# A change to a kernel

A Trainium2 kernel in raw Bass. Each change is traced through the code before it is run; then its result is given, and at the end why.

## The inputs

From the reference program:

~~~python
D_MODEL = 1024
BATCH = 1
SEQ = 256
DEPTH = 1
DEC_BATCH = 8
DEC_SEQ = 4
PAST_LEN = 2048
PAGE_SIZE = 128
GDN_HEADS = 8
GDN_DK = 128
GDN_DV = 128
GDN_CONV = 4
GDN_CHUNK = 64
QK_W = GDN_HEADS * GDN_DK
V_W = GDN_HEADS * GDN_DV
QKV_W = 2 * QK_W + V_W
CONF_DIM = D_MODEL
CONF_WIDTH = 31
MEM_LEN = 256
XA_HEADS = 4
XA_DH = D_MODEL // XA_HEADS
N_EXPERTS = 32
TOP_K = 4
D_FF = D_MODEL
SWIGLU_ALPHA = 1.702
SWIGLU_LIMIT = 7.0
SPLITS = (QKV_W, QKV_W + V_W, QKV_W + V_W + GDN_HEADS, QKV_W + V_W + 2 * GDN_HEADS,
          QKV_W + V_W + 2 * GDN_HEADS + 2 * CONF_DIM)
N_IN = SPLITS[-1] + 2 * D_MODEL
kernel_name = "hybrid_gdn_conformer_memxattn_moe_step"
~~~

The reference program's inputs, by name, type and shape:

~~~text
x_prompt: float32 [1, 256, 1024]
x_sample: float32 [8, 4, 1024]
mem_prompt: float32 [1, 256, 1024]
state_gdn: float32 [1, 8, 8, 128, 128]
state_gdn_conv: float32 [1, 8, 3, 3072]
state_conf_conv: float32 [1, 8, 30, 1024]
cache_mem_k: float32 [1, 8, 256, 4, 256]
cache_mem_v: float32 [1, 8, 256, 4, 256]
norm_mix: float32 [1, 1024]
w_in: float32 [1, 1024, 8208]
gdn_conv_w: float32 [1, 4, 3072]
gdn_a_log: float32 [1, 8]
gdn_dt_bias: float32 [1, 8]
gdn_norm: float32 [1, 128]
gdn_o: float32 [1, 1024, 1024]
conf_conv_w: float32 [1, 31, 1024]
conf_conv_b: float32 [1, 1024]
conf_ln_g: float32 [1, 1024]
conf_ln_b: float32 [1, 1024]
conf_pw2: float32 [1, 1024, 1024]
conf_pw2_b: float32 [1, 1024]
w_out: float32 [1, 1024, 1024]
norm_xa: float32 [1, 1024]
norm_mem: float32 [1, 1024]
xa_q: float32 [1, 1024, 1024]
xa_kv: float32 [1, 1024, 2048]
xa_o: float32 [1, 1024, 1024]
norm_ffn: float32 [1, 1024]
router_w: float32 [1, 1024, 32]
router_b: float32 [1, 32]
moe_w1: float32 [1, 32, 1024, 2048]
moe_b1: float32 [1, 32, 2048]
moe_w2: float32 [1, 32, 1024, 1024]
moe_b2: float32 [1, 32, 1024]
norm_final: float32 [1024]
~~~

## The kernel

This version passes the check below. Parts that the changes do not touch are left out, as marked.

~~~python
from contextlib import ExitStack
import concourse.bass as bass
from concourse import mybir
F32 = mybir.dt.float32
I32 = mybir.dt.int32
BF16 = mybir.dt.bfloat16
ALU = mybir.AluOpType
ACT = mybir.ActivationFunctionType
AX = mybir.AxisListType.X
P = 128
D = 1024
KC = D // P
SEQ, NB, DT = 256, 8, 4
NS = NB * DT
T = SEQ + NS
TT = (T + P - 1) // P
TROWS = [P, P, NS]
# ... lines 18 to 27 left out
E, TOPK = 32, 4
FC = D // P
CAP = 64
LEVELS = 7
RING = 12
PCOL = 256
EPI = 12
def build(nc, d):
    with ExitStack() as ctx:
        def sb(name, shape, dt=F32):
            return ctx.enter_context(nc.sbuf_tensor(name, shape, dt))
        def sem(name):
            return ctx.enter_context(nc.semaphore(name))
        bank = [ctx.enter_context(nc.psum_tensor(f"bank{i}", [P, 512], F32)) for i in range(8)]
        ident = sb("ident", [P, P])
# ... lines 43 to 48 left out
        slot_id = sb("slot_id", [P, CAP])
# ... lines 50 to 56 left out
        ring = sb("ring", [P, RING, 2048])
        xT = sb("xT", [P, KC, T])
        hT = sb("hT", [P, KC, T])
        arena = sb("arena", [P, 19200])
        SC = sb("SC", [P, 3, T])
# ... lines 62 to 68 left out
        def at(off, *shape):
            n = 1
            for s in shape:
                n *= s
            v = arena[:, off:off + n]
            if len(shape) == 2:
                return v.rearrange("p (a b) -> p a b", a=shape[0])
            if len(shape) == 3:
                return v.rearrange("p (a b c) -> p a b c", a=shape[0], b=shape[1])
            return v
# ... lines 79 to 125 left out
        PRE = len(pieces)
# ... lines 127 to 130 left out
        w_here = [sem(f"w_here{i}") for i in range(RING)]
        w_free = sem("w_free")
        ld_x, ld_par, ld_conf, ld_gdn, ld_small = [sem(f"ld_{n}") for n in ("x", "par", "conf", "gdn", "small")]
        ld_mem, ld_state, masks_made, pads_made, tr_done, proj_done = [
            sem(n) for n in ["ld_mem", "ld_state", "masks_made", "pads_made", "tr_done", "proj_done"]]
        sq_made, sq_used, root_in, root_made, norm_made, act_self = [
            sem(n) for n in ["sq_made", "sq_used", "root_in", "root_made", "norm_made", "act_self"]]
        dve_self, pool_self, sig_made, acc_made, ab_done, ab_dve = [
            sem(n) for n in ["dve_self", "pool_self", "sig_made", "acc_made", "ab_done", "ab_dve"]]
        ab_act, g_pe, g_dve, g_act, g_pool, st_out = [
            sem(n) for n in ["ab_act", "g_pe", "g_dve", "g_act", "g_pool", "st_out"]]
        stores, conf_tail_made, gdn_tail_made, conf_s_made, conf_made, conv_made = [
            sem(n) for n in ["stores", "conf_tail_made", "gdn_tail_made", "conf_s_made", "conf_made", "conv_made"]]
        mean_done, mean_read, centred, scaled, silu_made, st_conf_rows = [
            sem(n) for n in ["mean_done", "mean_read", "centred", "scaled", "silu_made", "st_conf_rows"]]
        st_gdn_rows, l2_read, l2_root, gl_made, banks_clear, gc_done = [
            sem(n) for n in ["st_gdn_rows", "l2_read", "l2_root", "gl_made", "banks_clear", "gc_done"]]
        gc_read, unit_made, o_made, scores_done, max_made, exp_made = [
            sem(n) for n in ["gc_read", "unit_made", "o_made", "scores_done", "max_made", "exp_made"]]
        probs_made, pt_done, pt_made, xo_done, xo_made, s_scores = [
# ... lines 151 to 170 stand in the diff
        def chain(eng, s):
            n = {}
            def link(ins, signal=None, value=None, wait=True, lag=0):
                to = s if signal is None else signal
                n[to.name] = n.get(to.name, 0) + 1
                ins.then_inc(to, 1)
                if wait:
                    eng.wait_ge(to, n[to.name] - lag if value is None else value)
# ... lines 179 to 216 left out
        def job_ready(eng, j):
            eng.wait_ge(proj_done, j + 1)
        def job_left(eng, j):
            eng.wait_ge(proj_free[j % 4], j // 4 + 1)
# ... lines 221 to 257 left out
        def half(off, *shape):
            n = 1
            for x in shape:
                n *= x
            v = arena[:, off:off + (n + 1) // 2].bitcast(BF16)[:, 0:n]
            if len(shape) == 2:
                return v.rearrange("p (a b) -> p a b", a=shape[0])
            return v
        def high(ap):
            n = ap.shape[-1]
            return ap.bitcast(BF16)[:, 1:2 * n:2]
# ... lines 269 to 277 left out
        pT_hi, pT_lo = half(1344, 2, P), half(1472, 2, P)
        v_lo = [half(2048 + 1024 * i, 2 * D) for i in range(2)]
        tok_hi, tok_lo = half(0, TT, D), half(1536, TT, D)
        logits, gates_, chosen, ties, run_a, run_b, place = [at(3072 + 96 * i, TT, E) for i in range(7)]
        top = at(3744, TT, 8)
        need = at(3768, 3)
# ... lines 284 to 302 stand in the diff
        y_rows = at(0, TT, D)
        sg_reader = ([(proj_free[j % 4], j // 4 + 1) for j in [J_GLU + 4 * (c // 2) + c % 2 for c in range(KC)]]
                     + [(z_made, c + 1) for c in range(KC)]
# ... lines 306 to 314 stand in the diff
        def w_slot(i):
            return (PRE + i) % RING
        def w_count(i):
            return 16 * ((PRE + i) // RING + 1)
        def flat3(ap):
            return ap.rearrange("p k n -> p (k n)")
# ... lines 321 to 323 left out
        def bank_rows(eng, n, rows):
            eng.wait_ge(tr_done, n + 1)
# ... lines 326 to 337 left out
        def step(eng, s, steps, h, name):
            eng.wait_ge(s, len(steps) * h + steps.index(name) + 1)
# ... lines 340 to 354 left out
        def _(sp):
            for n, src in enumerate(pieces):
# ... lines 357 to 364 left out
                dst = ring[:, n % RING, :]
                sp.dma_start(dst.rearrange("p (k n) -> p k n", k=src.shape[1]), src).then_inc(w_here[n % RING], 16)
            w1 = d["moe_w1"][0].rearrange("e (k p) n -> p e k n", p=P)
            w2 = d["moe_w2"][0].rearrange("e (k p) n -> p e k n", p=P)
            def expert_in(e, ready):
                for i in range(EPI):
                    ready(i)
                    dst = ring[:, (PRE + i) % RING, :]
                    if i < KC:
                        sp.dma_start(dst, w1[:, e, i, :]).then_inc(w_here[(PRE + i) % RING], 16)
                    else:
                        f = 2 * (i - KC)
                        sp.dma_start(dst.rearrange("p (k n) -> p k n", k=2),
                                     w2[:, e, f:f + 2, :]).then_inc(w_here[(PRE + i) % RING], 16)
            expert_in(0, lambda i: sp.wait_ge(*piece_read(PRE + i - RING)))
            with sp.Fori(1, E) as e:
                expert_in(e, lambda i: sp.wait_ge(w_free, e * EPI - EPI + (i + 1)))
        @block.gpsimd
        def _(pool):
# ... lines 384 to 420 left out
            for j in range(CW):
                wj = []
                for lo, hi in ((0, KC),):
                    c0 = CWO + KC * j + (0 if KC * j < 124 else 4)
                    if KC * j < 124 < KC * j + KC:
                        half = 124 - KC * j
# ... lines 427 to 457 left out
            for h in range(H):
# ... lines 459 to 471 left out
                step(pool, g_pe, PE_STEPS, h, "sample")
                own(pool.tensor_tensor(states, states, G["eg"][:, 2, DT - 1:NS:DT].unsqueeze(2).to_broadcast((P, NB, P)),
                                       ALU.mult), decayed_states)
                if h + 1 < H:
# ... lines 476 to 487 stand in the diff
            tr = [0]
            def turn(srcs, rows=None, step_=None):
                n = tr[0]
                tr[0] += 1
# ... lines 492 to 506 left out
            def piece(n):
                pe.wait_ge(w_here[n % RING], 16 * (n // RING + 1))
# ... lines 509 to 588 left out
            def head_rows(h):
                pe.wait_ge(spread_made, h + 1)
                tiles(0, lambda t: gl_wide[:, t, :], lambda t: causal[:, t // 2, :], small=False)
                tiles(1, lambda t: beta_wide[:, t, :], lambda t: ident[:, :], small=False).then_inc(rows_done, 1)
# ... lines 593 to 776 left out
            for b in range(NB):
                n = NP_CACHE + NB + b
                piece(n)
                pe.wait_ge(v_lo_made, b + 1)
# ... lines 781 to 813 left out
            pe.wait_ge(gates_made, 1)
            for t in range(TT):
                last = tp(bank[0][0:E, P * t:P * t + TROWS[t]], gates_[0:TROWS[t], t, :], ident[0:TROWS[t], 0:TROWS[t]])
            last.then_inc(gates_T_done, 1)
            pe.wait_ge(tr_free[0], 38)
            pe.wait_ge(tr_free[1], 38)
            def w_wait(e, i):
                pe.wait_ge(w_here[w_slot(i)], e * 16 + w_count(i))
            pe.wait_ge(gates_T_made, 1)
            pe.wait_ge(ld_b2, 16)
            for c in range(KC):
# ... lines 825 to 873 stand in the diff
                    with pe.Fori(0, n) as j:
                        r = pe.snap(r0 + j)
                        pe.wait_ge(xg_evac, e + 1)
# ... lines 877 to 924 stand in the diff
            with pe.Fori(2, E - 1) as e:
                extra(e, False)
# ... lines 927 to 934 stand in the diff
                for half in range(2):
                    turn([(hT[:, 4 * half + i, tile_cols[t]], P) for i in range(4)])
        @block.scalar
        def _(act):
# ... lines 939 to 955 left out
            def read_bank(n, dst, shape, rows=P, w=512):
                act.wait_ge(tr_done, n + 1)
                A(dst, view(4 + n % 2, rows, w, shape), ACT.Copy).then_inc(tr_free[n % 2], 1)
# ... lines 959 to 979 left out
            act.dma_start(rbias[:, :], d["router_b"].to_broadcast((P, E))).then_inc(ld_small, 16)
            act.dma_start(abias[:, 0, :], d["gdn_dt_bias"].to_broadcast((P, H))).then_inc(ld_small, 16)
            act.dma_start(abias[:, 1, :], d["gdn_a_log"].to_broadcast((P, H))).then_inc(ld_small, 16)
# ... lines 983 to 991 left out
            def q_raw(c):
# ... lines 993 to 1000 left out
                A(gdn_tail[:, c, GM:GM + NB * GM].rearrange("p (b s) -> p b s", s=GM),
                  s4(proj_bank(j)[:, SEQ:T])[:, :, DT - GM:DT], ACT.Copy).then_inc(proj_free[j % 4], 1)
# ... lines 1003 to 1014 left out
            def z_in(c):
# ... lines 1016 to 1018 left out
                A(zs[:, c, :], proj_bank(j), ACT.Copy).then_inc(proj_free[j % 4], 1)
# ... lines 1020 to 1041 left out
            for i in range(16):
                j = J_GATE + i
                job_ready(act, j)
                g_ = gate_a if i < KC else gate_b
                A(g_[:, i % KC, :], proj_bank(j), ACT.Sigmoid).then_inc(proj_free[j % 4], 1)
# ... lines 1047 to 1065 left out
            for h in range(H):
# ... lines 1067 to 1075 left out
                A(flat("x"), bank[6][:, 0:w3], ACT.Copy).then_inc(g_act, 1)
                for l in range(1, LEVELS):
                    for c in "ab":
                        t_ = chain_tiles(c, l)
                        P_(f"y{c}{l}")
                        A(flat("y")[:, P * t_[0]:P * (t_[-1] + 1)], bank[Y_BANK[c]][:, P * t_[0]:P * (t_[-1] + 1)],
                          ACT.Copy).then_inc(g_act, 1)
                    if l == 2:
                        P_("w_s")
                        A(flat("nwt")[:, SEQ:T], bank[5][:, 3 * P:3 * P + NS], ACT.Copy, scale=-1.0).then_inc(g_act, 1)
                    if l == 4:
                        P_("sample")
                        A(w_q_s.rearrange("p b i s -> p (b i s)"), bank[4][:, 0:64], ACT.Copy).then_inc(g_act, 1)
                P_("w")
                A(flat("nwt")[:, P:2 * P], bank[6][:, 3 * P:4 * P], ACT.Copy, scale=-1.0).then_inc(g_act, 1)
                P_("s1")
                A(s_one, bank[7][:, P:2 * P], ACT.Copy).then_inc(g_act, 1)
# ... lines 1093 to 1104 left out
            for p_ in range(8):
                j = J_KV + p_
                job_ready(act, j)
                dst = (mem_k if p_ < 4 else mem_v)[:, :, PCOL * (p_ % 4):PCOL * (p_ % 4 + 1)]
# ... lines 1109 to 1115 left out
            for c in range(KC):
                j = J_XQ + c
                job_ready(act, j)
                A(xq[:, c, :], proj_bank(j), ACT.Copy).then_inc(proj_free[j % 4], 1)
            sc = XC ** -0.5 * P ** -0.5
            for u in range(2 * XH + 1):
# ... lines 1122 to 1133 left out
                if u:
# ... lines 1135 to 1137 left out
                    A(xo[:, XC * h:XC * h + XC, P * t:P * (t + 1)],
                      bank[v % 2][:, ML:2 * ML].rearrange("p (c n) -> p c n", c=XC), ACT.Copy).then_inc(xo_made, 1)
            act.wait_ge(s_scores, NB)
            A(probs[:, 0, :], bank[6][:, 0:ML], ACT.Copy).then_inc(sT_made, 1)
            u = 2 * XH
            act.wait_ge(max_made, u + 1)
            own(A(probs[:, 1, :], bank[7][:, 0:ML], ACT.Exp, bias=stat[:, u:u + 1], scale=sc,
                  accum_out=stat[:, 16 + u:17 + u]), exp_made)
            act.dma_start(b2_rows, d["moe_b2"][0]).then_inc(ld_b2, 16)
            act.wait_ge(v_used, NB)
            A(xo[:, :, SEQ:T], bank[5][:, 0:KC * NS].rearrange("p (c n) -> p c n", c=KC), ACT.Copy).then_inc(xo_made, 1)
            for j in range(J_XO + 4, J_XO + 8):
# ... lines 1150 to 1155 stand in the diff
                own(A(tok_hi[0:r, i // 2, 512:1024], bank[4 + i % 2][0:r, :], ACT.Copy), hi_made)
            act.wait_ge(max_made, 2 * XH + 2)
            own(A(gates_, gates_, ACT.Exp), exp_made)
            def extra(e, first):
                n, r0 = load_rounds(act, e)
# ... lines 1161 to 1193 stand in the diff
            A(flat3(xg_lo), bank[3][:, 0:KC * CAP], ACT.Copy).then_inc(xlo_evac, 1)
            for e in (0, 1):
                extra(e, e == 0)
                expert(e, e == 0, False)
            with act.Fori(2, E - 1) as e:
                extra(e, False)
                expert(e, False, False)
# ... lines 1201 to 1207 stand in the diff
            for i in (1, 3, 5):
                r = TROWS[i // 2]
                act.wait_ge(tr_done, 76 + i + 1)
                A(y_rows[0:r, i // 2, 512:1024], bank[4 + i % 2][0:r, :], ACT.Copy).then_inc(tr_free[1], 1)
# ... lines 1212 to 1221 left out
        def _(dve):
            own = chain(dve, dve_self)
            V = nc.vector
            tt, ts, stt, cp = V.tensor_tensor, V.tensor_scalar, V.scalar_tensor_tensor, V.tensor_copy
            sq, root, norm = [0], [0], [0]
            def norm_root(b, scale, eps, n=KC, cols_=T):
# ... lines 1228 to 1230 left out
                ts(SC[:, 2, 0:cols_], bank[b][:, 0:cols_], scale, eps, ALU.mult, ALU.add).then_inc(root_in, 1)
                dve.wait_ge(root_made, root[0])
                own(V.reciprocal(SC[:, 2, 0:cols_], SC[:, 2, 0:cols_]))
            def rms(src, gain, dst, b=6, cols_=T):
                norm_root(b, 1.0 / D, 1e-6, KC, cols_)
                norm[0] += 1
                for k in range(KC):
                    ins = stt(dst(k), src(k), vec(gain, k), SC[:, 2, 0:cols_], ALU.mult, ALU.mult)
# ... lines 1239 to 1271 left out
            for k in range(KC):
                own(tt(cvx[:, k, 0:T], cvx[:, k, 0:T], SC[:, 2, :], ALU.subtract), centred, wait=False)
# ... lines 1274 to 1296 left out
            for c in range(QC):
# ... lines 1298 to 1301 left out
                for i in range(1, GC):
# ... lines 1303 to 1305 left out
                    else:
                        own(stt(acs, gdn_hist[:, c, :, i:i + DT], gdn_w(i, c), acs, ALU.mult, ALU.add), acc_made, wait=False)
# ... lines 1308 to 1320 left out
            def l2(n0, count, scale, eps, spread_to):
# ... lines 1322 to 1327 left out
                ts(SC[0:count, 2, :], bank[6][0:count, 0:T], scale, eps, ALU.mult, ALU.add).then_inc(root_in, 1)
# ... lines 1329 to 1458 left out
            def values_low(b):
                n = NP_CACHE + NB + b
                dve.wait_ge(w_here[n % RING], 16 * (n // RING + 1))
                if b >= 2:
                    dve.wait_ge(v_used, b - 1)
                tt(v_lo[b % 2], ring[:, n % RING, :], high(ring[:, n % RING, :]), ALU.subtract).then_inc(v_lo_made, 1)
# ... lines 1465 to 1487 left out
            pT_sum = bank[6][:, 0:ML].rearrange("p (m n) -> p m n", m=2)
            own(cp(pT_hi, pT_sum))
            own(tt(pT_lo, pT_sum, pT_hi, ALU.subtract), pt_made)
            for b in range(2, NB):
# ... lines 1492 to 1497 stand in the diff
                own(cp(tok_hi[0:r, i // 2, 0:512], bank[4 + i % 2][0:r, :]))
                own(tt(tok_lo[0:r, i // 2, 0:512], bank[4 + i % 2][0:r, :], tok_hi[0:r, i // 2, 0:512], ALU.subtract),
                    tr_free[0], (70 + i) // 2 + 1)
                dve.wait_ge(hi_made, i // 2 + 1)
                own(tt(tok_lo[0:r, i // 2, 512:D], bank[5][0:r, :], tok_hi[0:r, i // 2, 512:D], ALU.subtract),
# ... lines 1503 to 1532 left out
            own(tt(gates_, gates_, chosen, ALU.mult))
            own(V.tensor_reduce(need, gates_, AX, ALU.add))
            own(V.reciprocal(need, need))
            own(tt(gates_, gates_, need.unsqueeze(2).to_broadcast((P, TT, E)), ALU.mult), gates_made)
            dve.wait_ge(gates_T_done, 1)
            own(cp(gates_T, bank[0][0:E, 0:T]), gates_T_made)
# ... lines 1539 to 1544 stand in the diff
                own(tt(place[0:r, t, :], bank[7][0:r, E * t:E * (t + 1)], chosen[0:r, t, :], ALU.mult))
                own(ts(place[0:r, t, :], place[0:r, t, :], -1.0, None, ALU.add))
            cnt = bank[7][0:1, E * TT:E * (TT + 1)]
            own(ts(rounds_f[:, 0, :], cnt, float(CAP), None, ALU.is_gt))
            for j in range(2, (T - 1) // CAP + 1):
                own(stt(rounds_f[:, 0, :], cnt, float(CAP * j), rounds_f[:, 0, :], ALU.is_gt, ALU.add))
            own(cp(rounds_f[:, 1, :], rounds_f[:, 0, :]))
            r_ = running(rounds_f[:, 1:2, :], rounds_f[:, 2:3, :], E, slice(0, 1))
            own(tt(rounds_f[:, 3:4, :], r_, rounds_f[:, 0:1, :], ALU.subtract))
            own(cp(rounds[:, 0, :], rounds_f[:, 0, :]))
            own(cp(rounds[:, 1, :], rounds_f[:, 3, :]), rounds_made)
# ... lines 1556 to 1571 stand in the diff
                link(ts(gate_, gate_, 7.0, None, ALU.min), first_sig)
                link(tt(l3, hb(1), bias1(e, 1), ALU.add))
# ... lines 1574 to 1588 stand in the diff
                        def link(ins, *_):
                            c0[0] += 1
                            ins.then_inc(ex_dve, 1)
# ... lines 1592 to 1639 stand in the diff
                    if s is None:
                        n[0] += 1
                        ins.then_inc(ex_self, 1)
                        dve.wait_ge(ex_self, at_ + n[0])
                    else:
# ... lines 1645 to 1676 stand in the diff
                extra(e, e == 0)
                expert(e, e == 0, False, e * N_E)
            with dve.Fori(2, E - 1) as e:
                extra(e, False)
# ... lines 1681 to 1690 stand in the diff
                dve.wait_ge(tr_done, 76 + i + 1)
                own(cp(y_rows[0:r, i // 2, 0:512], bank[4 + i % 2][0:r, :]), tr_free[0], (76 + i) // 2 + 1)
INS = ["x_prompt", "x_sample", "mem_prompt", "state_gdn", "state_gdn_conv", "state_conf_conv", "cache_mem_k",
       "cache_mem_v", "norm_mix", "w_in", "gdn_conv_w", "gdn_a_log", "gdn_dt_bias", "gdn_norm", "gdn_o",
# ... lines 1695 to 1714 left out
~~~

## The check

Each version is built for the chip and then run in the instruction-level simulator with its race detector on. The run must end, and the outputs must be finite and agree with the reference within bounds. A version can fail by a data race, a semaphore race, a deadlock, NaN or inf, wrong values, a read of memory that it has not written, or a refusal by the build. The simulator fills memory that was never written with NaN and refuses most reads of bytes that still belong to an earlier tile.

## Change 1, to the kernel above

~~~diff
--- before.py
+++ after.py
@@ -151,20 +151,20 @@
             sem(n) for n in ["probs_made", "pt_done", "pt_made", "xo_done", "xo_made", "s_scores"]]
         sT_made, v_used, logits_done, chosen_made, counts_done, rounds_made = [
             sem(n) for n in ["sT_made", "v_used", "logits_done", "chosen_made", "counts_done", "rounds_made"]]
-        p_made, pg_made, xg_done, xg_evac, gate_made, sigm_made = [
-            sem(n) for n in ["p_made", "pg_made", "xg_done", "xg_evac", "gate_made", "sigm_made"]]
-        act_made, ysb_made, yt_done, ytok_evac, cg_done, cg_evac = [
-            sem(n) for n in ["act_made", "ysb_made", "yt_done", "ytok_evac", "cg_done", "cg_evac"]]
+        p_made, xg_done, xg_evac, gate_made, sigm_made, act_made = [
+            sem(n) for n in ["p_made", "xg_done", "xg_evac", "gate_made", "sigm_made", "act_made"]]
         scat_done, scat_add, ex_self, ex_pe, ex_dve, ex_actv = [
             sem(n) for n in ["scat_done", "scat_add", "ex_self", "ex_pe", "ex_dve", "ex_actv"]]
-        lo_made, hi_made, gates_made, gates_T_done, gates_T_made, b2_done = [
-            sem(n) for n in ["lo_made", "hi_made", "gates_made", "gates_T_done", "gates_T_made", "b2_done"]]
-        b2_added, ld_b2, xlo_evac, yhi_evac, ylo_made, cgl_made = [
-            sem(n) for n in ["b2_added", "ld_b2", "xlo_evac", "yhi_evac", "ylo_made", "cgl_made"]]
+        lo_dve, lo_pool, hi_made, gates_made, gates_T_done, gates_T_made, b2_done = [
+            sem(n) for n in ["lo_dve", "lo_pool", "hi_made", "gates_made", "gates_T_done", "gates_T_made", "b2_done"]]
+        hot_made, turned, hot_T_made, gate_slot_made = [
+            sem(n) for n in ["hot_made", "turned", "hot_T_made", "gate_slot_made"]]
+        b2_added, ld_b2, xlo_evac, yhi_evac, ylo_made = [
+            sem(n) for n in ["b2_added", "ld_b2", "xlo_evac", "yhi_evac", "ylo_made"]]
         scores_rows, decay_in, decay_exp, xt_start = [sem(n) for n in ["scores_rows", "decay_in", "decay_exp", "xt_start"]]
         rows_done, kv_turned, spread_made, decayed_states, st_prompt = [
             sem(n) for n in ["rows_done", "kv_turned", "spread_made", "decayed_states", "st_prompt"]]
-        v_lo_made = sem("v_lo_made")
+        v_lo_made, tail_clear = sem("v_lo_made"), sem("tail_clear")
         z_made, l2_done, l2_inv = [sem(n) for n in ["z_made", "l2_done", "l2_inv"]]
         tr_free = [sem(f"tr_free{i}") for i in range(2)]
         proj_free = [sem(f"proj_free{i}") for i in range(4)]
@@ -284,19 +284,21 @@
         rounds_f = at(3776, 4, E)[0:1]
         ex_off = at(3904, E)
         ex_place = at(3936, TT)
-        xg_hi, xg_lo = half(4096, KC, CAP), half(4352, KC, CAP)
-        gate_, lin_, sig_ = at(4608, FC * CAP), at(5120, FC * CAP), at(5632, FC * CAP)
-        act_ = at(6144, FC, CAP)
-        y_hi, y_lo = half(6656, D)[0:CAP], half(7168, D)[0:CAP]
-        cg_hi, cg_lo = half(7680, T)[0:CAP], half(7824, T)[0:CAP]
-        onehot, pg = half(7968, TT, CAP), at(8064, TT, CAP)
-        ex_xg_hi, ex_xg_lo = half(8256, KC, CAP), half(8512, KC, CAP)
-        ex_act = at(8768, FC, CAP)
-        ex_y_hi, ex_y_lo = half(9280, D)[0:CAP], half(9792, D)[0:CAP]
-        ex_cg_hi, ex_cg_lo = half(10304, T)[0:CAP], half(10448, T)[0:CAP]
-        ex_onehot, ex_pg = half(10592, TT, CAP), at(10688, TT, CAP)
-        b2_rows = at(10880, D)[0:E]
-        gates_T = at(11904, T)[0:E]
+        ident_b, slot_pair = half(3940, P), at(4004, 2 * CAP)
+        gates_hl = half(4132, TT * E, 2)
+        hot_in, hot_out = half(4228, TT, CAP), half(4324, TT, 2 * CAP)
+        gate_sel, gate_parts, gate_slot = half(4516, TT, 2), at(4520, 2), at(4522, 1)
+        xg_hi, xg_lo = half(4608, KC, CAP), half(4864, KC, CAP)
+        gate_, lin_, sig_ = at(5120, FC * CAP), at(5632, FC * CAP), at(6144, FC * CAP)
+        act_ = at(6656, FC * CAP)
+        act_pair = half(6656, FC, 2 * CAP)
+        y_hi, y_lo = half(7168, D), half(7680, D)
+        hot_T = half(8192, T)
+        ex_xg, ex_act = at(8336, KC, CAP), at(8848, FC, CAP)
+        ex_y, ex_cg = at(9360, D)[0:CAP], at(10384, T)[0:CAP]
+        ex_onehot, ex_pg = half(10672, TT, CAP), at(10768, TT, CAP)
+        b2_rows = at(10960, D)[0:E]
+        gates_T = at(11984, T)[0:E]
         W_LO_ARENA = 6
         w_lo = [half(12544 + 1024 * i, 2 * D) for i in range(W_LO_ARENA)] + [
             hflat[:, 1024 * i:1024 * (i + 1)].bitcast(BF16) for i in range(KC - W_LO_ARENA)]
@@ -306,9 +308,33 @@
                      + [(silu_made, k + 1) for k in range(KC - 1)] + [(norm_made, 2)]
                      + [(conv_made, c + 1) for c in range(QC)])
         XPE = {"gather": 1, "hidden": 2, "gates": 3, "output": 4, "scatter": 5}
-        XDVE = {"onehot": 4, "xg": 9, "gate": 11, "act": 15, "cg": 16, "y": 18, "add": 19}
-        XACT = {"xg": 1, "sig": 2, "cg": 3, "y": 4}
-        XP, XD, XA = 4 + KC, 18 + KC, 4
+        XDVE = {"onehot": 2, "pg": 3, "xg": 5, "gate": 7, "act": 11, "cg": 12, "y": 14, "add": 15}
+        XACT = {"sig": 1}
+        XP, XD, XA = 4 + KC, 14 + KC, 1
+        def lo_slot(i):
+            return i if i < KC else i - KC
+        def lo_ready(eng, e, i):
+            if isinstance(e, int) and e == 0:
+                if i < KC:
+                    eng.wait_ge(lo_pool, i + 1)
+                elif i % 2:
+                    eng.wait_ge(lo_pool, KC + (i - KC) // 2 + 1)
+                else:
+                    eng.wait_ge(lo_dve, (i - KC) // 2 + 1)
+            elif i % 2:
+                eng.wait_ge(lo_pool, e * 6 + (4 + i // 2 + 1))
+            else:
+                eng.wait_ge(lo_dve, e * 6 + (i // 2 + 1 - 4))
+        def lo_free(eng, e, i):
+            if i >= KC:
+                eng.wait_ge(w_free, e * EPI + (i - KC + 1))
+            elif not (isinstance(e, int) and e == 0):
+                eng.wait_ge(w_free, e * EPI - EPI + (KC + i + 1 if i < EPI - KC else i + 1))
+        def low_part(eng, e, i):
+            eng.wait_ge(w_here[w_slot(i)], e * 16 + w_count(i))
+            lo_free(eng, e, i)
+            w = ring[:, w_slot(i), :]
+            return eng.tensor_tensor(w_lo[lo_slot(i)], w, high(w), ALU.subtract)
         def at_least(eng, s, v):
             if not isinstance(v, int) or v > 0:
                 eng.wait_ge(s, v)
@@ -476,12 +502,15 @@
                     spread(h + 1)
             states_out(H - 1)
             pool.wait_ge(proj_done, J_XO + 8)
-            for k in range(KC):
-                if k == W_LO_ARENA:
+            for i in range(KC):
+                if i == W_LO_ARENA:
                     pool.wait_ge(logits_done, 1)
-                pool.wait_ge(w_here[w_slot(k)], w_count(k))
-                w = ring[:, w_slot(k), :]
-                pool.tensor_tensor(w_lo[k], w, high(w), ALU.subtract).then_inc(lo_made, 1)
+                low_part(pool, 0, i).then_inc(lo_pool, 1)
+            for i in range(KC + 1, EPI, 2):
+                low_part(pool, 0, i).then_inc(lo_pool, 1)
+            with pool.Fori(1, E) as e:
+                for i in range(1, EPI, 2):
+                    low_part(pool, e, i).then_inc(lo_pool, 1)
         @block.tensor
         def _(pe):
             mm, tp = nc.tensor.matmul, nc.tensor.transpose
@@ -825,49 +854,56 @@
                 if c >= 2:
                     pe.wait_ge(b2_added, c - 1)
                 mm(bank[4 + c % 2][:, 0:T], b2_rows[:, P * c:P * (c + 1)], gates_T, start=True, stop=True).then_inc(b2_done, 1)
-            def gather(hot, signal):
-                for b, part in ((0, tok_hi), (3, tok_lo)):
+            def gather(hot, signal, banks):
+                for n, (b, part) in enumerate(zip(banks, (tok_hi, tok_lo))):
+                    own = n == 0 or banks[0] != banks[1]
+                    end = n == 1 or banks[0] != banks[1]
                     for k in range(KC):
                         for t in range(TT):
-                            r = TROWS[t]
-                            last = mm(bank[b][:, CAP * k:CAP * (k + 1)], part[0:r, t, P * k:P * (k + 1)], hot[0:r, t, :],
-                                      start=(k == 0 and t == 0), stop=(k == KC - 1 and t == TT - 1),
+                            last = mm(bank[b][:, CAP * k:CAP * (k + 1)], part[:, t, P * k:P * (k + 1)], hot[:, t, :],
+                                      start=(own and k == 0 and t == 0), stop=(end and k == KC - 1 and t == TT - 1),
                                       skip_group_check=True)
                 last.then_inc(signal, 1)
-            def hidden(hi, lo, e, signal):
-                for k in range(KC):
-                    w_wait(e, k)
-                    pe.wait_ge(lo_made, e * KC + (k + 1))
-                    for f in range(2 * FC):
-                        out = bank[1 + f // FC][:, CAP * (f % FC):CAP * (f % FC + 1)]
-                        w_hi = high(ring[:, w_slot(k), P * f:P * (f + 1)])
-                        mm(out, w_hi, hi[:, k, :], start=(k == 0 and f % FC == 0), stop=False, skip_group_check=True)
-                        mm(out, w_hi, lo[:, k, :], start=False, stop=False, skip_group_check=True)
-                        last = mm(out, w_lo[k][:, P * f:P * (f + 1)], hi[:, k, :], start=False,
-                                  stop=(k == KC - 1 and f % FC == FC - 1), skip_group_check=True)
-                    if signal is w_free or k == KC - 1:
-                        last.then_inc(signal, 1)
-            def output(a, e, signal, to):
-                for i in range(4):
-                    w_wait(e, KC + i)
-                    for f in range(2 * i, 2 * i + 2):
+            def hidden(e, k):
+                lo_ready(pe, e, k)
+                for f in range(2 * FC):
+                    out = bank[1 + f // FC][:, CAP * (f % FC):CAP * (f % FC + 1)]
+                    w_hi = high(ring[:, w_slot(k), P * f:P * (f + 1)])
+                    mm(out, w_hi, xg_hi[:, k, :], start=(k == 0 and f % FC == 0), stop=False, skip_group_check=True)
+                    mm(out, w_hi, xg_lo[:, k, :], start=False, stop=False, skip_group_check=True)
+                    last = mm(out, w_lo[k][:, P * f:P * (f + 1)], xg_hi[:, k, :], start=False,
+                              stop=(k == KC - 1 and f % FC == FC - 1), skip_group_check=True)
+                last.then_inc(w_free, 1)
+            def output(e):
+                for i in range(KC, EPI):
+                    lo_ready(pe, e, i)
+                    for f in range(2 * (i - KC), 2 * (i - KC) + 2):
                         for n in range(2):
                             o = 1024 * (f % 2) + 512 * n
-                            last = mm(bank[to[n]][0:CAP, :], a[:, f, :], ring[:, w_slot(KC + i), o:o + 512],
-                                      start=(f == 0), stop=(f == FC - 1))
-                    if signal is w_free or i == 3:
-                        last.then_inc(signal, 1)
-            def turn_gates(pg_, signal):
+                            mm(bank[6 + n][:, :], act_pair[:, f, :], high(ring[:, w_slot(i), o:o + 512]),
+                               start=(f == 0), stop=False)
+                            last = mm(bank[6 + n][:, :], act_pair[:, f, :], w_lo[lo_slot(i)][:, o:o + 512],
+                                      start=False, stop=(f == FC - 1))
+                    last.then_inc(w_free, 1)
+            def turn_hot(e):
+                pe.wait_ge(hot_made, e + 1)
+                at_least(pe, scat_add, e * 8)
                 for t in range(TT):
-                    r = TROWS[t]
-                    last = (tp if t else mm)(bank[5][0:CAP, P * t:P * t + r], pg_[0:r, t, :], ident[0:r, 0:r])
-                last.then_inc(signal, 1)
-            def scatter(c, y, g_, signal):
+                    n = TROWS[t]
+                    mm(bank[4][:, P * t:P * t + n], hot_out[:, t, :], ident_b[:, 0:n], start=True, stop=True)
+                for t in range(TT):
+                    last = mm(bank[4][:, T:T + 2], hot_out[:, t, :], gate_sel[:, t, :], start=(t == 0), stop=(t == TT - 1))
+                last.then_inc(turned, 1)
+            def scatter(e, c):
+                if c == 0:
+                    pe.wait_ge(hot_T_made, e + 1)
+                    pe.wait_ge(ylo_made, e * 2 + 2)
+                if c >= 2:
+                    pe.wait_ge(scat_add, e * 8 + (c - 1))
                 out = bank[4 + c % 2][:, 0:T]
                 f_ = slice(P * c, P * (c + 1))
-                mm(out, y[0][:, f_], g_[0], start=True, stop=False)
-                mm(out, y[0][:, f_], g_[1], start=False, stop=False)
-                mm(out, y[1][:, f_], g_[0], start=False, stop=True).then_inc(signal, 1)
+                mm(out, y_hi[:, f_], hot_T, start=True, stop=False)
+                mm(out, y_lo[:, f_], hot_T, start=False, stop=True).then_inc(scat_done, 1)
             def extra(e, first):
                 n, r0 = load_rounds(pe, e)
                 with pe.If(n > 0):
@@ -877,48 +913,57 @@
                         pe.wait_ge(xlo_evac, e + 1)
                         if not first:
                             at_least(pe, scat_add, e * 8 - 8)
+                            pe.wait_ge(hot_T_made, e)
                         pe.wait_ge(ex_dve, r * XD + XDVE["onehot"])
-                        gather(ex_onehot, ex_pe)
+                        gather(ex_onehot, ex_pe, (0, 0))
                         pe.wait_ge(ex_dve, r * XD + XDVE["xg"])
-                        pe.wait_ge(ex_actv, r * XA + XACT["xg"])
-                        hidden(ex_xg_hi, ex_xg_lo, e, ex_pe)
-                        turn_gates(ex_pg, ex_pe)
+                        for k in range(KC):
+                            w_wait(e, k)
+                            for f in range(2 * FC):
+                                last = mm(bank[1 + f // FC][:, CAP * (f % FC):CAP * (f % FC + 1)],
+                                          ring[:, w_slot(k), P * f:P * (f + 1)], ex_xg[:, k, :],
+                                          start=(k == 0 and f % FC == 0), stop=(k == KC - 1 and f % FC == FC - 1),
+                                          skip_group_check=True)
+                        last.then_inc(ex_pe, 1)
+                        for t in range(TT):
+                            rows = TROWS[t]
+                            last = tp(bank[5][0:CAP, P * t:P * t + rows], ex_pg[0:rows, t, :], ident[0:rows, 0:rows])
+                        last.then_inc(ex_pe, 1)
                         pe.wait_ge(ex_dve, r * XD + XDVE["act"])
-                        output(ex_act, e, ex_pe, (0, 3))
+                        for i in range(4):
+                            w_wait(e, KC + i)
+                            for f in range(2 * i, 2 * i + 2):
+                                for m in range(2):
+                                    o = 1024 * (f % 2) + 512 * m
+                                    last = mm(bank[3 * m][0:CAP, :], ex_act[:, f, :], ring[:, w_slot(KC + i), o:o + 512],
+                                              start=(f == 0), stop=(f == FC - 1))
+                        last.then_inc(ex_pe, 1)
                         pe.wait_ge(ex_dve, r * XD + XDVE["y"])
                         for c in range(KC):
                             if c >= 2:
                                 pe.wait_ge(ex_dve, r * XD + XDVE["add"] + c - 2)
-                            scatter(c, (ex_y_hi, ex_y_lo), (ex_cg_hi, ex_cg_lo), ex_pe)
+                            mm(bank[4 + c % 2][:, 0:T], ex_y[:, P * c:P * (c + 1)], ex_cg,
+                               start=True, stop=True).then_inc(ex_pe, 1)
                         pe.wait_ge(ex_dve, r * XD + XD)
-            def scatter_last(e):
-                pe.wait_ge(cgl_made, e)
-                pe.wait_ge(ylo_made, e)
-                for c in range(KC):
-                    if c >= 2:
-                        pe.wait_ge(scat_add, e * 8 - 8 + (c - 1))
-                    scatter(c, (y_hi, y_lo), (cg_hi, cg_lo), scat_done)
-            def gates_last(e):
-                pe.wait_ge(pg_made, e)
-                at_least(pe, scat_add, e * 8 - 8)
-                turn_gates(pg, cg_done)
             def expert(e, first, last_one):
                 pe.wait_ge(xg_evac, e + 1)
                 pe.wait_ge(xlo_evac, e + 1)
-                hidden(xg_hi, xg_lo, e, w_free)
-                if not first:
-                    gates_last(e)
+                for k in range(KC):
+                    hidden(e, k)
+                    if not first and 2 <= k < 6:
+                        scatter(e - 1, 2 * k - 4)
+                        scatter(e - 1, 2 * k - 3)
+                    if k == 6:
+                        turn_hot(e)
                 if not last_one:
                     pe.wait_ge(p_made, e + 2)
-                    gather(onehot, xg_done)
-                if not first:
-                    scatter_last(e)
+                    gather(hot_in, xg_done, (0, 3))
                 pe.wait_ge(act_made, e + 1)
-                output(act_, e, w_free, (6, 7))
+                output(e)
             pe.wait_ge(rounds_made, 1)
             pe.wait_ge(b2_added, KC)
             pe.wait_ge(p_made, 1)
-            gather(onehot, xg_done)
+            gather(hot_in, xg_done, (0, 3))
             for e in (0, 1):
                 extra(e, e == 0)
                 expert(e, e == 0, False)
@@ -927,8 +972,8 @@
                 expert(e, False, False)
             extra(E - 1, False)
             expert(E - 1, False, True)
-            gates_last(E)
-            scatter_last(E)
+            for c in range(KC):
+                scatter(E - 1, c)
             sum_squares(6)
             pe.wait_ge(norm_made, 6)
             for t in range(TT):
@@ -1150,6 +1195,7 @@
                 job_left(act, j)
             squares(lambda k: xT[:, k, :])
             take_root()
+            act.wait_ge(tail_clear, 1)
             for i in (1, 3, 5):
                 r = TROWS[i // 2]
                 act.wait_ge(tr_done, 70 + i + 1)
@@ -1161,33 +1207,24 @@
                 with act.If(n > 0):
                     with act.Fori(0, n) as j:
                         r = act.snap(r0 + j)
-                        act.wait_ge(ex_pe, r * XP + XPE["gather"])
-                        A(flat3(ex_xg_lo), bank[3][:, 0:KC * CAP], ACT.Copy).then_inc(ex_actv, 1)
                         act.wait_ge(ex_dve, r * XD + XDVE["gate"])
                         A(sig_, gate_, ACT.Sigmoid, scale=1.702).then_inc(ex_actv, 1)
-                        act.wait_ge(ex_pe, r * XP + XPE["gates"])
-                        A(ex_cg_hi, bank[5][0:CAP, 0:T], ACT.Copy).then_inc(ex_actv, 1)
-                        act.wait_ge(ex_pe, r * XP + XPE["output"])
-                        for i in range(2):
-                            last = A(ex_y_hi[:, 512 * i:512 * i + 512], bank[3 * i][0:CAP, :], ACT.Copy)
-                        last.then_inc(ex_actv, 1)
             def results(e):
                 act.wait_ge(w_free, e * EPI)
-                at_least(act, scat_done, e * 8 - 8)
+                act.wait_ge(gate_slot_made, e)
                 for i in range(2):
-                    last = A(y_hi[:, 512 * i:512 * i + 512], bank[6 + i][0:CAP, :], ACT.Copy)
-                last.then_inc(yhi_evac, 1)
-            def gates_in(e):
-                act.wait_ge(cg_done, e)
-                A(cg_hi, bank[5][0:CAP, 0:T], ACT.Copy).then_inc(cg_evac, 1)
+                    A(y_hi[:, 512 * i:512 * i + 512], bank[6 + i][:, :], ACT.Copy, scale=gate_slot).then_inc(yhi_evac, 1)
             def expert(e, first, last_one):
                 if not first:
                     results(e)
-                    gates_in(e)
+                act.wait_ge(turned, e + 1)
+                A(gate_parts, bank[4][:, T:T + 2], ACT.Copy)
+                A(hot_T, bank[4][:, 0:T], ACT.Copy).then_inc(hot_T_made, 1)
                 act.wait_ge(gate_made, e + 1)
                 A(sig_, gate_, ACT.Sigmoid, scale=1.702).then_inc(sigm_made, 1)
                 if not last_one:
                     act.wait_ge(xg_done, e + 2)
+                    act.wait_ge(w_free, e * EPI + KC)
                     A(flat3(xg_lo), bank[3][:, 0:KC * CAP], ACT.Copy).then_inc(xlo_evac, 1)
             act.wait_ge(rounds_made, 1)
             act.wait_ge(xg_done, 1)
@@ -1201,7 +1238,6 @@
             extra(E - 1, False)
             expert(E - 1, False, True)
             results(E)
-            gates_in(E)
             act.wait_ge(scat_add, 8 * E)
             squares(lambda k: xT[:, k, :])
             take_root()
@@ -1492,6 +1528,8 @@
                 values_low(b)
             residual(J_XO)
             rms(lambda k: xT[:, k, :], "norm_ffn", lambda k: hT[:, k, :])
+            own(V.memset(tok_hi[:, TT - 1, :], 0.0))
+            own(V.memset(tok_lo[:, TT - 1, :], 0.0), tail_clear)
             for i in (0, 2, 4):
                 r = TROWS[i // 2]
                 dve.wait_ge(tr_done, 70 + i + 1)
@@ -1539,6 +1577,11 @@
             own(V.memset(place, -1.0))
             own(V.memset(ex_off, float(CAP)))
             dve.wait_ge(stores, 48)
+            own(cp(ident_b, ident[:, :]))
+            own(cp(slot_pair.rearrange("p (n i) -> p n i", i=2), slot_id[:, :].unsqueeze(2).to_broadcast((P, CAP, 2))))
+            g_flat = gates_.rearrange("p t e -> p (t e)")
+            own(cp(gates_hl[:, :, 0], g_flat))
+            own(tt(gates_hl[:, :, 1], g_flat, gates_hl[:, :, 0], ALU.subtract))
             dve.wait_ge(counts_done, 1)
             for t in range(TT):
                 r = TROWS[t]
@@ -1556,16 +1599,12 @@
             for c in range(KC):
                 dve.wait_ge(b2_done, c + 1)
                 own(tt(xT[:, c, :], xT[:, c, :], bank[4 + c % 2][:, 0:T], ALU.add), b2_added)
-            def one_hot(dst, place_, t):
-                r = TROWS[t]
-                return ts(dst[0:r, t, :], slot_id[0:r, :], place_(t, r), None, ALU.is_equal)
-            def gate_hot(dst, place_, e, t):
-                r = TROWS[t]
-                return ts(dst[0:r, t, :], slot_id[0:r, :], place_(t, r), gates_[0:r, t, bass.ds(e, 1)],
-                          ALU.is_equal, ALU.mult)
+            def one_hot(dst, slots, e, n):
+                return tt(dst, slots[:, 0:n].unsqueeze(1).to_broadcast((P, TT, n)),
+                          place[:, :, bass.ds(e, 1)].to_broadcast((P, TT, n)), ALU.is_equal)
             def bias1(e, lin):
                 return prm[:, bass.ds(e * 16 + (B1O + 8 * lin), 8)].unsqueeze(2).to_broadcast((P, FC, CAP))
-            def swiglu(e, link, first_sig, sig_wait, act_out, last_sig):
+            def swiglu(e, link, first_sig, sig_wait, act_out):
                 hb = lambda i: bank[1 + i][:, 0:FC * CAP].rearrange("p (f n) -> p f n", f=FC)
                 g3, l3 = gate_.rearrange("p (f n) -> p f n", f=FC), lin_.rearrange("p (f n) -> p f n", f=FC)
                 link(tt(g3, hb(0), bias1(e, 0), ALU.add))
@@ -1574,15 +1613,10 @@
                 link(ts(lin_, lin_, 7.0, -7.0, ALU.min, ALU.max))
                 link(stt(lin_, lin_, 1.0, gate_, ALU.add, ALU.mult))
                 sig_wait()
-                link(tt(act_out.rearrange("p f n -> p (f n)"), lin_, sig_, ALU.mult), last_sig)
-            def low(e, k):
-                w = ring[:, w_slot(k), :]
-                dve.wait_ge(w_here[w_slot(k)], e * 16 + w_count(k))
-                tt(w_lo[k], w, high(w), ALU.subtract).then_inc(lo_made, 1)
+                link(tt(act_out, lin_, sig_, ALU.mult))
             def extra(e, first):
                 n, r0 = load_rounds(dve, e)
                 with dve.If(n > 0):
-                    pc = lambda t, r: ex_place[0:r, t:t + 1]
                     c0 = [0]
                     with dve.Fori(0, n) as j:
                         r = dve.snap(r0 + j)
@@ -1592,48 +1626,37 @@
                             dve.wait_ge(ex_dve, r * XD + c0[0])
                         link(ts(ex_place, place[:, :, bass.ds(e, 1)].rearrange("p t o -> p (t o)"),
                                 ex_off[:, bass.ds(e, 1)], None, ALU.subtract))
-                        for t in range(TT):
-                            link(one_hot(ex_onehot, pc, t))
+                        link(tt(ex_onehot, slot_id[:, :].unsqueeze(1).to_broadcast((P, TT, CAP)),
+                                ex_place.unsqueeze(2).to_broadcast((P, TT, CAP)), ALU.is_equal))
                         assert c0[0] == XDVE["onehot"]
-                        for t in range(TT):
-                            link(gate_hot(ex_pg, pc, e, t))
+                        link(tt(ex_pg, ex_onehot, gates_[:, :, bass.ds(e, 1)].to_broadcast((P, TT, CAP)), ALU.mult))
                         link(ts(ex_off[:, bass.ds(e, 1)], ex_off[:, bass.ds(e, 1)], float(CAP), None, ALU.add))
                         dve.wait_ge(ex_pe, r * XP + XPE["gather"])
-                        link(cp(flat3(ex_xg_hi), bank[0][:, 0:KC * CAP]))
+                        link(cp(flat3(ex_xg), bank[0][:, 0:KC * CAP]))
                         assert c0[0] == XDVE["xg"]
                         dve.wait_ge(ex_pe, r * XP + XPE["hidden"])
-                        swiglu(e, link, None, lambda: dve.wait_ge(ex_actv, r * XA + XACT["sig"]), ex_act, None)
+                        swiglu(e, link, None, lambda: dve.wait_ge(ex_actv, r * XA + XACT["sig"]), flat3(ex_act))
                         assert c0[0] == XDVE["act"] and XDVE["gate"] == XDVE["act"] - 4
-                        dve.wait_ge(ex_actv, r * XA + XACT["cg"])
-                        link(tt(ex_cg_lo, bank[5][0:CAP, 0:T], ex_cg_hi, ALU.subtract))
-                        dve.wait_ge(ex_actv, r * XA + XACT["y"])
+                        dve.wait_ge(ex_pe, r * XP + XPE["gates"])
+                        link(cp(ex_cg, bank[5][0:CAP, 0:T]))
+                        dve.wait_ge(ex_pe, r * XP + XPE["output"])
                         for i in range(2):
-                            c_ = slice(512 * i, 512 * i + 512)
-                            link(tt(ex_y_lo[:, c_], bank[3 * i][0:CAP, :], ex_y_hi[:, c_], ALU.subtract))
+                            link(cp(ex_y[:, 512 * i:512 * i + 512], bank[3 * i][0:CAP, :]))
                         assert c0[0] == XDVE["y"]
                         for c in range(KC):
                             dve.wait_ge(ex_pe, r * XP + XPE["scatter"] + c)
                             link(tt(xT[:, c, :], xT[:, c, :], bank[4 + c % 2][:, 0:T], ALU.add))
                         assert c0[0] == XD
-            N_E = 4
-            def hot_gates(e):
-                at_least(dve, cg_done, e - 1)
-                for t in range(TT):
-                    last = gate_hot(pg, lambda t, r: place[0:r, t, bass.ds(e - 1, 1)], e - 1, t)
-                last.then_inc(pg_made, 1)
             def y_low(e):
-                dve.wait_ge(yhi_evac, e)
                 for i in range(2):
                     c_ = slice(512 * i, 512 * i + 512)
-                    last = tt(y_lo[:, c_], bank[6 + i][0:CAP, :], y_hi[:, c_], ALU.subtract)
-                last.then_inc(ylo_made, 1)
-            def cg_low(e):
-                dve.wait_ge(cg_evac, e)
-                tt(cg_lo, bank[5][0:CAP, 0:T], cg_hi, ALU.subtract).then_inc(cgl_made, 1)
-            def add_in(e):
-                for c in range(KC):
-                    dve.wait_ge(scat_done, e * 8 - 8 + (c + 1))
-                    tt(xT[:, c, :], xT[:, c, :], bank[4 + c % 2][:, 0:T], ALU.add).then_inc(scat_add, 1)
+                    dve.wait_ge(yhi_evac, e * 2 - 1 + i)
+                    stt(y_lo[:, c_], bank[6 + i][:, :], gate_slot, y_hi[:, c_], ALU.mult, ALU.subtract).then_inc(ylo_made, 1)
+            def add_in(e, c):
+                dve.wait_ge(scat_done, e * 8 - 8 + (c + 1))
+                tt(xT[:, c, :], xT[:, c, :], bank[4 + c % 2][:, 0:T], ALU.add).then_inc(scat_add, 1)
+            def low(e, i):
+                low_part(dve, e, i).then_inc(lo_dve, 1)
             def expert(e, first, last_one, at_):
                 n = [0]
                 def link(ins, s=None, v=None):
@@ -1645,32 +1668,40 @@
                         ins.then_inc(s, 1)
                         dve.wait_ge(s, v)
                 if not first:
-                    hot_gates(e)
+                    low(e, 0)
+                    y_low(e)
+                    dve.wait_ge(turned, e)
+                one_hot(hot_out, slot_pair, e, 2 * CAP)
+                cp(gate_sel, gates_hl.rearrange("p (t e) i -> p t e i", e=E)[:, :, bass.ds(e, 1), :]
+                   .rearrange("p t o i -> p t (o i)")).then_inc(hot_made, 1)
+                if not first:
+                    low(e, 2)
+                    for c in range(0, 2):
+                        add_in(e, c)
+                    low(e, 4)
+                    for c in range(2, 6):
+                        add_in(e, c)
+                    low(e, 6)
+                    for c in range(6, KC):
+                        add_in(e, c)
                 if not last_one:
                     dve.wait_ge(xg_done, e + 1)
-                    for t in range(TT):
-                        last = one_hot(onehot, lambda t, r: place[0:r, t, bass.ds(e + 1, 1)], t)
-                    last.then_inc(p_made, 1)
-                if not first:
-                    y_low(e)
+                    one_hot(hot_in, slot_id, e + 1, CAP).then_inc(p_made, 1)
+                dve.wait_ge(hot_T_made, e + 1)
+                link(tt(gate_slot, gate_parts[:, 0:1], gate_parts[:, 1:2], ALU.add), gate_slot_made, e + 1)
+                low(e, KC)
                 dve.wait_ge(w_free, e * EPI + KC)
                 def swi_link(ins, s=None):
                     link(ins, s, None if s is None else e + 1)
-                swiglu(e, swi_link, gate_made, lambda: dve.wait_ge(sigm_made, e + 1), act_, act_made)
-                if not first:
-                    cg_low(e)
+                swiglu(e, swi_link, gate_made, lambda: dve.wait_ge(sigm_made, e + 1), act_)
+                tt(act_.bitcast(BF16)[:, 0:2 * FC * CAP:2], act_, high(act_), ALU.subtract).then_inc(act_made, 1)
                 if not last_one:
                     dve.wait_ge(xg_done, e + 2)
                     cp(flat3(xg_hi), bank[0][:, 0:KC * CAP]).then_inc(xg_evac, 1)
-                if not first:
-                    add_in(e)
-                if not last_one:
-                    for k in range(KC):
-                        low(e + 1, k)
+                low(e, KC + 2)
                 assert n[0] == N_E, n[0]
-            for t in range(TT):
-                ins = one_hot(onehot, lambda t, r: place[0:r, t, 0:1], t)
-                own(ins, p_made if t == 2 else dve_self)
+            N_E = 5
+            own(one_hot(hot_in, slot_id, 0, CAP), p_made)
             dve.wait_ge(xg_done, 1)
             own(cp(flat3(xg_hi), bank[0][:, 0:KC * CAP]), xg_evac)
             for e in (0, 1):
@@ -1681,10 +1712,9 @@
                 expert(e, False, False, e * N_E)
             extra(E - 1, False)
             expert(E - 1, False, True, (E - 1) * N_E)
-            hot_gates(E)
             y_low(E)
-            cg_low(E)
-            add_in(E)
+            for c in range(KC):
+                add_in(E, c)
             rms(lambda k: xT[:, k, :], "norm_final", lambda k: hT[:, k, :])
             for i in (0, 2, 4):
                 r = TROWS[i // 2]
~~~

### Trace

1. Hunks in order.
- Semaphores: `pg_made`, `cg_*`, `cgl_made`, `lo_made` and the unused `ysb_made`, `yt_done`, `ytok_evac` go. `lo_dve`, `lo_pool`, `hot_made`, `turned`, `hot_T_made`, `gate_slot_made`, `tail_clear` come: 8 out, 7 in.
- Arena: everything from 3940 to 12272 is laid out anew.
- Constants: `XDVE`, `XACT`, `XP/XD/XA`, plus `lo_slot`, `lo_ready`, `lo_free`, `low_part`.
- Pool: makes low parts for e=0 (i=0..7, 9, 11), then odd i.
- PE: `gather` over full rows, `hidden` per k, `output` with 128 rows into banks 6, 7, `turn_hot` in bank 4, `scatter` interleaved; the extra path goes to fp32.
- ACT: gate scaling in `results`, evacuation of `hot_T` and `gate_parts`.
- DVE: tail memsets, split gates, broadcast one-hots, new expert order, `N_E = 5`.

2. Do the arena tiles overlap? `ident_b` 3940–4004, `slot_pair` –4132, `gates_hl` –4228 (192 bf16), `hot_in` –4324, `hot_out` –4516, `gate_sel` –4519, `gate_parts` 4520–4522, `gate_slot` 4522. `xg_hi` 4608–4864, `xg_lo` –5120, three of 512 to 6656, `act_` –7168, `y_hi` –7680, `y_lo` –8192, `hot_T` –8336, `ex_xg` –8848, `ex_act` –9360, `ex_y` –10384, `ex_cg` –10672, `ex_onehot` –10768, `ex_pg` –10960, `b2_rows` –11984, `gates_T` –12272, below 12544. They do not overlap. The early `b2_rows` DMA now also covers 11904–11984; which earlier buffer lived there stands in lines left out.

3. Low-part counts. Pool makes 8+2=10 at e=0, then 6 per expert. `lo_ready` for odd i: e*6+4+i//2+1; e=1, i=1 gives 11, correct. DVE makes `low(0, 8)` and `low(0, 10)`, then 0, 2, 4, 6, 8, 10. The formula e*6+i//2-3 gives 3 at e=1, i=0, and 189 at e=31, i=10... 186+5-3=188; the total is 2+6*31=188. The second figure is the right one.

4. Is a `w_lo` slot overwritten early? Slots 0..3 serve i and i+8. For i=8, `lo_free` waits `w_free` ≥ 12e+1, after `hidden(e, 0)`. For i=1 of e, it waits 12(e-1)+10, after output piece 9. For i=5, 12(e-1)+6, after `hidden(e-1, 5)`. Each is the last reader. `w_free` gains 8+4=12 per expert. The ring slot is released by the same count, and PE has waited for the low part that read it.

5. Can the interleave lock up? Trip e=1: DVE `low(1,0)` needs `w_free` 9, from `output(0)`, whose `act_made` and low parts 8 and 10 were issued in DVE's trip 0. `y_low(1)` needs `yhi_evac` 1 and 2; ACT needs `w_free` 12 and `gate_slot_made` 1, both earlier. PE does hidden 0, 1, 2, then scatters 0, 1. DVE does low 2, adds 0, 1, low 4, adds 2..5, low 6, adds 6, 7. PE scatters 2, 3 after hidden 3 and 4, 5 after hidden 4; hidden 4 needs only adds 0, 1 passed. Scatter 7 wants `scat_add` 6, adds 0..5. Hidden 6 wants low 6, behind add 5, whose scatter is done. `turn_hot(1)` wants 8, served by adds 6, 7. PE then waits `p_made` 3, made before DVE waits `hot_T_made`. No cycle. The last trip skips the gather, and the eight final scatters wait `hot_T_made` 32 and `ylo_made` 64.

6. Banks. Bank 4: `turn_hot` follows all adds; ACT reads after `turned`; PE writes again after `hot_T_made`, in `scatter` or in `extra` through `pe.wait_ge(hot_T_made, e)`. Banks 6 and 7: ACT reads 6 then 7, and DVE reads each after its own `yhi_evac` (`e * 2 - 1 + i`), so they are in different banks. `output(e)` follows `scatter(e-1)`, which waited `ylo_made`. Bank 5: its last add is inside `scat_add >= e * 8`. The PSUM page of the Trainium skill makes same-bank access by two engines an error; no such pair is open.

7. Do the three `start=True` products and the gate product in bank 4 damage each other? The PSUM page says `first_mm` clears bits, not data. `hot_T` columns are complete before the gate group starts, and that group runs t=0..2 without another start. 290 columns fit.

8. Reuse of SBUF. `hot_out`: DVE waits `turned` e. `hot_in`: `xg_done` e+1. `hot_T`: ACT waits `turned`, behind `scatter(e-1)`. `y_hi`: the dropped `scat_done` wait is covered by `w_free` 12e, since matmuls complete in order and `output(e-1)` follows `scatter(e-2)`; the y_low reader is covered through `ylo_made`. `gate_parts`: `gate_slot_made`. `gate_slot`: rewritten after `yhi_evac`. `act_`: rewritten after `w_free` 12e+8, past `output(e-1)`.

9. Arithmetic. `slot_pair` doubles each slot; rows 2n and 2n+1 are one slot. In `act_pair` even elements become act minus high, odd elements are the high half. The in-place subtract writes only the low half of the word it reads, and the preceding product is waited through `ex_self`. The scatter sums both rows, each scaled by the gate hi+lo. The result is right.

10. Full-row reads. `place` is memset to -1, so tail rows of the one-hots are 0; `tok_hi` and `tok_lo` tails are memset and `tail_clear` holds ACT's row writes. The memsets cover 1024–1536 and 2560–3072; `pT` and `v_lo` there were read by PE before the `J_XO` residual. Tail rows of `gates_` feed the gate product: NaN×0 would be NaN. The exp, reduce and reciprocal already ran over all 128 rows; their initial fill is in lines left out.

11. Counts: place 1, onehot 2, pg 3, off 4, xg 5, gate 7, act 11, cg 12, y 14, adds to 22 = XD. PE: 4+8=12. `ex_self` per expert: g3, l3, clamp, stt, product = 5 = `N_E`.

12. Operands: `stt` has one PSUM tensor, an SBUF scalar and an SBUF tensor. ACT takes scale as a [P,1] pointer. Full 128-row matmuls match bf16 with bf16; the extra path is fp32 with fp32. Pool touches only SBUF. The extra gather puts both parts into bank 0 under one start.

13. Weighing: no fault followed. The riskiest access is the early overwrite of shared `w_lo` slots 0..3, closed by `eng.wait_ge(w_free, e * EPI + (i - KC + 1))`. What remains is the unseen owner of 11904–11984 and the tail of `gates_`. The forecast is a pass.

Verdict before the run: it passes the check (chance of passing: 77 in 100).

### Result

The version passed the check. It also gave the right result on a Trainium2 chip.

## Why change 1 passed

A near version failed with a data race:

~~~text
RaceCondition: Single-core race (core 0)
WRITE(arena) without proper synchronization with prior op READ(arena) that updates stores to 32, but this WRITE only waited on stores >= 0. The prior op is SDMA packets on HWDGE queue of Activation (qActDynamicHW) engines 0,1,2,3,4,5,6,7,8,9,10,11,12,13,14,15 (#38 on engine 0).
Prior Instruction I-8726 : ACT DMACopy wait:S[proj_free3]>=23 out=[dt.float32@out_mem_k_set:[[1024, 128], [131072, 2], [1, 1024]]] in=[dt.float32@arena_set+4096:[[19200, 128], [1024, 2], [1, 1024]]] queue=qActDynamicHW mode=Copy oob_is_err=True cce_op=AluOpType.bypass single_packet=False ant_dge_precooked=True  update:S[stores]+=16
[cut]
~~~

From that version to this one:

~~~diff
--- before.py
+++ after.py
@@ -1577,4 +1577,5 @@
             own(V.memset(place, -1.0))
             own(V.memset(ex_off, float(CAP)))
+            dve.wait_ge(stores, 48)
             own(cp(ident_b, ident[:, :]))
             own(cp(slot_pair.rearrange("p (n i) -> p n i", i=2), slot_id[:, :].unsqueeze(2).to_broadcast((P, CAP, 2))))
@@ -1582,5 +1583,4 @@
             own(cp(gates_hl[:, :, 0], g_flat))
             own(tt(gates_hl[:, :, 1], g_flat, gates_hl[:, :, 0], ALU.subtract))
-            dve.wait_ge(stores, 48)
             dve.wait_ge(counts_done, 1)
             for t in range(TT):
~~~

The easiest place to break was the early fill of the relaid arena. `slot_pair` spans words 4004–4132 and `gates_hl` spans 4132–4228. In the near version's message, the out_mem_k store on the Activation queue reads `arena_set+4096` as 2 × 1024 words per partition, 4096–6144. `ident_b` ends at 4004, so the first of the new copies to touch that range is likely the `slot_pair` copy, at 4096–4132; the message names only the reading DMA.

What keeps it right is `dve.wait_ge(stores, 48)` standing before `own(cp(ident_b, ident[:, :]))`. The message says the DMA's completion takes `stores` to 32 while the write had waited only for >= 0; 48 includes 32. In the near version the same wait stood after the four new writes (three copies and a subtract), before `counts_done`, so it protected only later writes. The old layout put `xg_hi` at 4096 too, but its write came after this wait.

The rule is in the DMA page of the Trainium skill: a DMA's full semaphore count settles its bytes and a part of it does not, so a write over its source must be ordered after that DMA's completion, here by this kernel's `dve.wait_ge(stores, 48)`. The other risks close as traced: `lo_free` and `lo_ready` for `w_lo`, and `hot_T_made` and `scat_add` for bank 4.

The trace in hindsight. The forecast was right, but the deciding hazard was never examined. Step 2 compared the new tiles with each other and asked about an earlier owner only for 11904–11984.

Step 13: "What remains is the unseen owner of 11904–11984 and the tail of `gates_`" is false. Words 4096–4228 also had an earlier reader, the out_mem_k store, closed by `dve.wait_ge(stores, 48)`.

Step 3's first figure, 189 at e=31, i=10, is false; 186+5-3=188, as the step itself then settles.

Step 12's "the extra path is fp32 with fp32" is false for the extra gather, which multiplies the bf16 `tok_hi` and `tok_lo` by the bf16 `ex_onehot`; only its hidden, gate, output and scatter products are fp32. That pairing is legal, so the forecast does not change.

Steps 4 to 9, 11 and the rest of 12 recount correctly. Steps 2 and 10 rested partly on left-out lines; the result settles both doubts for this run.

To carry over. When new tiles are laid over an arena and filled early, check each range against DMA stores still reading it, and check that the wait for their full count stands before the first new write.
